# A change to a kernel

A Trainium2 kernel in raw Bass. Each change is traced through the code before it is run; then its result is given, and at the end why.

## The inputs

From the reference program:

~~~python
D_MODEL = 1024
BATCH = 1
SEQ = 256
DEPTH = 1
DEC_BATCH = 1
DEC_SEQ = 1024
PAST_LEN = 128
N_META = 16
RWKV_HEADS = 8
RWKV_HEAD_DIM = 64
RWKV_WIDTH = RWKV_HEADS * RWKV_HEAD_DIM
DIFF_HEADS = 4
DIFF_QK_DIM = 64
DIFF_V_DIM = 2 * DIFF_QK_DIM
DIFF_WIDTH = DIFF_HEADS * DIFF_V_DIM
MIX_WIDTH = RWKV_WIDTH + DIFF_WIDTH
DIFF_QK_WIDTH = DIFF_HEADS * 2 * DIFF_QK_DIM
IN_WIDTH = 3 * RWKV_WIDTH + 2 * DIFF_QK_WIDTH + DIFF_WIDTH
DECAY_LORA = 64
AAA_LORA = 64
GATE_LORA = 160
CONV_WIDTH = 3
ROPE_THETA = 500000.0
ROPE_DIMS = DIFF_QK_DIM // 4
D_FF = -(-8 * D_MODEL // (3 * 256)) * 256
Q_BLOCK = 128
NORM_EPS = 1e-6
GN_EPS = 64e-5
DECAY_SCALE = math.exp(-0.5)
kernel_name = "hymba_rwkv7_diffattn_encoder"
~~~

The reference program's inputs, by name, type and shape:

~~~text
x_prompt: float32 [1, 256, 1024]
x_sample: float32 [1, 1024, 1024]
meta_tokens: float32 [16, 1024]
ln1_g: float32 [1, 1024]
w_in: float32 [1, 1024, 3072]
conv_rkv: float32 [1, 3, 1536]
mix_w: float32 [1, 2, 1024]
mix_a: float32 [1, 2, 1024]
mix_g: float32 [1, 1024]
decay_w0: float32 [1, 2, 512]
decay_w1: float32 [1, 2, 1024, 64]
decay_w2: float32 [1, 2, 64, 512]
aaa_a0: float32 [1, 2, 512]
aaa_a1: float32 [1, 2, 1024, 64]
aaa_a2: float32 [1, 2, 64, 512]
gate_g1: float32 [1, 1024, 160]
gate_g2: float32 [1, 160, 512]
k_k: float32 [1, 512]
k_a: float32 [1, 512]
r_k: float32 [1, 8, 64]
lnx_g: float32 [1, 512]
lnx_b: float32 [1, 512]
q_norm_g: float32 [1, 64]
k_norm_g: float32 [1, 64]
diff_lambdas: float32 [1, 4, 64]
subln_g: float32 [1, 128]
w_out: float32 [1, 1024, 1024]
ln2_g: float32 [1, 1024]
w_gate: float32 [1, 1024, 2816]
w_up: float32 [1, 1024, 2816]
w_down: float32 [1, 2816, 1024]
~~~

## The kernel

This version passes the check below. Parts that the changes do not touch are left out, as marked.

~~~python
import math
from contextlib import ExitStack
import numpy as np
import concourse.bass as bass
from concourse import mybir
from concourse.alu_op_type import AluOpType as ALU
F32 = mybir.dt.float32
F32R = mybir.dt.float32r
ACT = mybir.ActivationFunctionType
AX_X = mybir.AxisListType.X
ds = bass.ds
P = 128
D = 1024
META = 16
LEN_A, LEN_B = META + 256, META + 1024
TOK = LEN_A + LEN_B
# ... lines 17 to 19 left out
OUT_TILES = 10
SPLIT = 5
HALF = SPLIT * P
CH = 64
CH_A, CH_B = -(-LEN_A // CH), -(-LEN_B // CH)
CHUNKS = CH_A + CH_B
PAD_B = CH_A * CH
PTOK = CHUNKS * CH
TT = -(-TOK // P)
RW = 512
FT = RW // P
HEADS = 4
# ... lines 32 to 38 left out
GS = 4
NG = -(-CHUNKS // GS)
UNITS = GS * 2 * FT
# ... lines 42 to 53 left out
def shape_constants():
# ... lines 55 to 63 left out
    for d in range(2):
        before = s[:, None] < t[None, :] if d == 0 else s[:, None] > t[None, :]
# ... lines 66 to 99 left out
PRIMED = 2
class Ctx(ExitStack):
# ... lines 102 to 106 left out
    def ps(self, name, shape=(P, 512)):
        return self.enter_context(self.nc.psum_tensor(f"{self.stage}_{name}", list(shape), F32))
# ... lines 109 to 115 left out
    def prime(self, eng):
        for sem in self.sems:
            eng.sem_inc(sem, PRIMED)
class Chain:
    def __init__(self, eng, sem, base=0):
        self.eng, self.sem, self.base, self.n = eng, sem, base, 0
    def __call__(self, ins):
        self.n += 1
        ins.then_inc(self.sem, 1)
        self.eng.wait_ge(self.sem, PRIMED + self.base + self.n)
# ... lines 126 to 131 left out
        last = nc.tensor.matmul(out[:, w * head.shape[1]:(w + 1) * head.shape[1]], squares[:, w * P:(w + 1) * P], head,
                                start=True, stop=True)
# ... lines 134 to 137 left out
        last = nc.tensor.matmul(out[:, w * P:w * P + tn], values[:, w * P:(w + 1) * P], ident[:, 0:tn],
                                start=True, stop=True)
# ... lines 140 to 147 left out
def norm_in(nc, g):
    with Ctx(nc, "n1") as c:
# ... lines 150 to 154 left out
        small = c.sb("ident", (P, P))
# ... lines 156 to 159 left out
        high, rest = c.sem("high"), c.sem("rest")
        c.callback(c.reset)
        with nc.Block() as block:
            @block.sync
            def _(sp):
                c.prime(sp)
                for lo, hi, sem in GROUPS:
# ... lines 167 to 171 left out
            def _(act):
# ... lines 173 to 178 left out
                nc.scalar.copy(xn[:, 0:1], ss[:, 0:1]).then_inc(squared, 1)
                act.wait_ge(squared, PRIMED + 2)
                nc.scalar.activation(rms[:, :], rstd[:, :], ACT.Sqrt).then_inc(rooted, 1)
                with act.Fori(0, TT) as i:
                    act.wait_ge(taken, PRIMED + i + 1)
                    nc.scalar.copy(g.nh[:, :, ds(i * P, P)], g.nT[:, :, ds(i * P, P)]).then_inc(high, 1)
            @block.vector
            def _(dve):
# ... lines 187 to 193 left out
                def remainder(i):
                    dve.wait_ge(high, PRIMED + i + 1)
                    at = ds(i * P, P)
                    nc.vector.tensor_tensor(g.nl[:, :, at], g.nT[:, :, at], g.nh[:, :, at].bitcast(F32), ALU.subtract
                                            ).then_inc(rest, 1)
# ... lines 199 to 225 left out
def project(nc, g):
    MT = 3072 // P
    CONV = 3 * FT
    with Ctx(nc, "pj") as c:
# ... lines 230 to 236 left out
        copied = [c.sem(f"copied{s}") for s in range(2)]
# ... lines 238 to 241 left out
        line = lambda t: t[:, :, :].rearrange("p k n -> p (k n)")
        STEPS = MT // 2
        c.callback(c.reset)
        with nc.Block() as block:
            @block.sync
            def _(sp):
# ... lines 248 to 252 left out
                def store(i, s, conv):
                    if conv:
                        sp.wait_ge(conved[s], PRIMED + i + 1)
                    else:
                        sp.wait_ge(copied[s], PRIMED + TN * i + TN)
# ... lines 258 to 271 left out
            def _(pe):
                with pe.Fori(0, STEPS) as i:
                    for s in range(2):
                        pe.wait_ge(cut_rest[s], PRIMED + i + 1)
                        for n in range(TN):
                            pe.wait_ge(copied[s], PRIMED + TN * i)
# ... lines 278 to 284 left out
            def _(act):
                def cut_weights(i, s):
                    act.wait_ge(w_in[s], PRIMED + 16 * i + 16)
                    act.wait_ge(done[s], PRIMED + TN * i)
                    nc.scalar.copy(line(w[s][0]), line(packed[s])).then_inc(cut_high[s], 1)
                def copy_out(i, s):
                    act.wait_ge(stored[s], PRIMED + 16 * i)
                    for n in range(TN):
                        act.wait_ge(done[s], PRIMED + TN * i + n + 1)
                        nc.scalar.copy(raw[s][:, CUTS[n]:CUTS[n + 1]], acc[s][n][:, 0:CUTS[n + 1] - CUTS[n]]
                                       ).then_inc(copied[s], 1)
# ... lines 296 to 304 left out
            def _(dve):
# ... lines 306 to 311 left out
                with dve.Fori(0, CONV // 2) as i:
                    chained = Chain(dve, chain, i * 6)
                    for s in range(2):
                        dve.wait_ge(copied[s], PRIMED + TN * i + TN)
# ... lines 316 to 334 left out
def lora_in(nc, g):
    CASES = [("mix_w", 0), ("mix_a", 0), ("mix_w", 1), ("mix_a", 1), ("mix_g", 0)]
    ORDER = [4, 0, 1, 2, 3]
    with Ctx(nc, "lo") as c:
# ... lines 339 to 343 left out
        loaded, mixed_s, copied, chain = c.sem("loaded"), c.sem("mixed_s"), c.sem("copied"), c.sem("chain")
# ... lines 345 to 349 left out
        with nc.Block() as block:
            @block.sync
            def _(sp):
                c.prime(sp)
                sp.dma_start(w[:, :, :], g.lora1).then_inc(loaded, 16)
                sp.wait_ge(copied, PRIMED + 5)
# ... lines 356 to 360 left out
            def _(pool):
                for t in (g.hid, hidg):
                    nc.gpsimd.memset(t[:, :, LEN_A:PAD_B], 0.0)
                    nc.gpsimd.memset(t[:, :, PAD_B + LEN_B:PTOK], 0.0).then_inc(zeroed, 1)
            @block.vector
            def _(dve):
                nT = g.nT
                tile = lambda t, k: t[:, ds(k, 1), 0:TOK].rearrange("p a t -> p (a t)")
                def difference(k):
                    chained = Chain(dve, chain, 2 * k)
                    d, x = tile(delta, k), tile(nT, k)
                    for lo, ln, _p in SEQS:
                        hi = lo + ln
# ... lines 374 to 379 left out
                for turn, m in enumerate(ORDER):
                    mix, d = CASES[m]
                    with dve.Fori(0, KT // 2) as i:
                        for s in range(2):
                            if turn == 0:
                                difference(2 * i + s)
                            dve.wait_ge(used[s], PRIMED + turn * (KT // 2) + i)
# ... lines 387 to 391 left out
            def _(pe):
                pe.wait_ge(loaded, PRIMED + 16)
                for turn, m in enumerate(ORDER):
                    lo, wd = cols[m]
                    if turn:
                        pe.wait_ge(copied, PRIMED + turn)
                    for k in range(KT):
                        pe.wait_ge(mixed_s, PRIMED + turn * KT + k + 1)
# ... lines 400 to 409 left out
            def _(act):
                for turn, m in enumerate(ORDER):
                    act.wait_ge(used[1], PRIMED + (turn + 1) * (KT // 2))
                    wd = cols[m][1]
# ... lines 414 to 424 left out
                    last.then_inc(copied, 1)
def prep(nc, g):
    with Ctx(nc, "pr") as c:
# ... lines 428 to 430 left out
        heads, head_sum, ident = c.sb("heads", (P, P)), c.sb("head_sum", (P, 2)), c.sb("ident", (P, P))
# ... lines 432 to 437 left out
        st = c.sb("st", (P, 2, 2 * TT))
# ... lines 439 to 446 left out
        sig_w, sig_a, summed, exped = c.sem("sig_w"), c.sem("sig_a"), c.sem("summed"), c.sem("exped")
# ... lines 448 to 451 left out
        with nc.Block() as block:
            @block.sync
            def _(sp):
# ... lines 455 to 457 left out
                sp.dma_start(ident[:, :], g.small_of("ident")).then_inc(consts, 16)
# ... lines 459 to 461 left out
                def load(f):
# ... lines 463 to 465 left out
                    for n, t in enumerate((k, r, v)):
                        for a, ln, p in SEQS:
                            row = ((1, 0, 2)[n] * FT + f) * P
                            sp.dma_start(t[s][:, p:p + ln], g.proj[row:row + P, a:a + ln]).then_inc(loaded[s], 16)
# ... lines 470 to 488 left out
            def _(pe):
                def product(ps, lhsT, rhs, sem):
                    for lo in range(0, PTOK, 512):
                        hi = min(lo + 512, PTOK)
# ... lines 493 to 498 left out
                def spread_norms(f):
                    pe.wait_ge(rows, PRIMED + f + 1)
                    pe.wait_ge(sig_a, PRIMED + 2 * f)
                    spread(nc, psa, q, ident, PTOK).then_inc(spreads, 1)
# ... lines 503 to 524 left out
            def _(act):
# ... lines 526 to 529 left out
                def root(f):
                    act.wait_ge(floored, PRIMED + f + 1)
                    nc.scalar.activation(st[:, 0, :], st[:, 0, :], ACT.Sqrt).then_inc(rooted, 1)
                def to_rows(f):
                    act.wait_ge(inverted, PRIMED + f + 1)
                    nc.scalar.copy(q[:, :].rearrange("p (a b) -> p a b", b=HD), by_rows(st[:, 1, :], 2)).then_inc(rows, 1)
# ... lines 536 to 538 left out
                for f in range(FT):
# ... lines 540 to 548 left out
                    for d in range(2):
                        nc.scalar.copy(sx[d][:, :, 4, :], chunked(v[f % 2])).then_inc(vcopied, 1)
                    if ahead:
                        square(f + 1)
                    for d in range(2):
# ... lines 554 to 557 left out
                        nc.scalar.activation(e1[:, :], cs[d][:, :], ACT.Exp, scale=-DECAY).then_inc(exped, 1)
                        nc.scalar.activation(ex[d][:, :], ex[d][:, :], ACT.Exp, scale=-DECAY).then_inc(exped, 1)
                        nc.scalar.activation(cs[d][:, :], cs[d][:, :], ACT.Exp, scale=DECAY).then_inc(exped, 1)
# ... lines 561 to 564 left out
            def _(dve):
                def floor(f):
                    dve.wait_ge(sums, PRIMED + f + 1)
                    nc.vector.tensor_scalar(st[:, 0, :], psq[:, 0:2 * TT], 1e-24, None, ALU.max).then_inc(floored, 1)
                def invert(f):
                    dve.wait_ge(rooted, PRIMED + f + 1)
                    nc.vector.reciprocal(st[:, 1, :], st[:, 0, :]).then_inc(inverted, 1)
# ... lines 572 to 575 left out
                for f in range(FT):
# ... lines 577 to 608 left out
                    for d in range(2):
                        dve.wait_ge(exped, PRIMED + 6 * f + 3 * d + 3)
# ... lines 611 to 630 left out
def solve_in(nc, g):
    VSETS = -(-FT * CHUNKS // UNITS)
    with Ctx(nc, "si") as c:
# ... lines 634 to 650 left out
        with nc.Block() as block:
# ... lines 652 to 684 left out
            def _(pe):
                mm = nc.tensor.matmul
                pe.wait_ge(consts, 16)
                for grp in range(NG):
# ... lines 689 to 692 left out
                    for n in steps_of(grp):
                        for d in range(2):
                            for f in range(FT):
                                at = ((n % GS * 2 + d) * FT + f) * CH
# ... lines 697 to 729 left out
            def _(dve):
                for grp in range(NG):
                    dve.wait_ge(diag_copied, grp + 1)
                    nc.vector.transpose(g.at[:, grp, :, :], diag[grp % 2][:, :, :].rearrange("p u c -> p c u")).then_inc(turned, 1)
                for k in range(VSETS):
                    q0, q1 = k * UNITS, min((k + 1) * UNITS, FT * CHUNKS)
# ... lines 736 to 745 left out
    for lo in range(0, NG, PAIR):
# ... lines 747 to 755 left out
def solve_out(nc, g):
    with Ctx(nc, "so") as c:
# ... lines 758 to 768 left out
        with nc.Block() as block:
# ... lines 770 to 800 left out
            def _(pe):
                mm = nc.tensor.matmul
# ... lines 803 to 855 left out
def chunks(nc, g):
    J, W, LAST = FT, FT * CH, CHUNKS - 1
    with Ctx(nc, "ch") as c:
# ... lines 859 to 884 left out
        both = (0, 1)
# ... lines 886 to 889 left out
        with nc.Block() as block:
            @block.sync
            def _(sp):
# ... lines 893 to 916 left out
                def load_v(lo, hi, sem):
                    sp.dma_start(vt[:, :, lo:hi, :].rearrange("p f c t -> p f (c t)"),
                                 v_in[:, :, lo:hi, :].rearrange("p f c t -> p f (c t)")).then_inc(sem, 16)
# ... lines 920 to 941 left out
            def _(pe):
                mm = nc.tensor.matmul
                TILES = ((0, 0), (0, 1), (1, 0), (1, 1))
                def v_of(d, n, x, j):
                    at = chunk_at(d, n)
# ... lines 947 to 1005 left out
                def s_step(n):
# ... lines 1007 to 1010 left out
                    for j in range(J):
# ... lines 1012 to 1018 left out
                        for x, d in TILES:
                            last[d] = mm(seq_ps[d][HALVES[x ^ d], cols], by_b[d][n % 2][HALVES[x], j, 1, :], ust[d][HALVES[x], j, :],
# ... lines 1021 to 1023 left out
                def y_step(n):
# ... lines 1025 to 1031 left out
                    for j in range(J):
                        to = lambda x, d: k_ps[d][HALVES[x ^ d], j // 2, Y + j % 2 * CH:Y + (j % 2 + 1) * CH]
                        for x, d in TILES:
                            mm(to(x, d), v_of(d, n, x, j), by_k[d][n % 2][HALVES[x], j, 1, :],
                               start=True, stop=False)
                        for x, d in TILES:
                            mm(to(x, d), state[d][n % 2][HALVES[x], j, :], ra_of(d, n, x, j, 1),
                               start=False, stop=False)
                        for x, d in TILES:
                            last[d] = mm(to(x, d), ust[d][HALVES[x], j, :], by_b[d][n % 2][HALVES[x], j, 0, :],
# ... lines 1042 to 1062 left out
            def _(act):
                copy = nc.scalar.copy
                def keep_b(d, n):
                    act.wait_ge(b_ready[d], n + 1)
                    copy(flat(bst[d][:, :, :]), seq_ps[d][:, 0:W]).then_inc(b_copied[d], 1)
                def keep_u(d, n):
                    act.wait_ge(u_ready[d], n + 1)
                    copy(flat(ust[d][:, :, :]), seq_ps[d][:, W:2 * W]).then_inc(u_copied[d], 1)
                def keep_y(d, n):
# ... lines 1072 to 1074 left out
                    copy(ys[d][n % 2][:, :, :].rearrange("p (a j) t -> p a (j t)", a=2), k_ps[d][:, :, Y:Y + 2 * CH]
# ... lines 1076 to 1082 left out
            def _(dve):
# ... lines 1084 to 1114 left out
                for slot in range(3):
                    for d in both:
                        nc.vector.tensor_copy(ops[d][slot][:, :, 4, :], wide(mask["same"], 1, (P, J, CH))).then_inc(filled, 1)
# ... lines 1118 to 1139 left out
def mix_out(nc, g):
    with Ctx(nc, "mo") as c:
# ... lines 1142 to 1144 left out
        st = c.sb("st", (P, 2, 2 * TT))
        heads, head_mean, ident = c.sb("heads", (P, P)), c.sb("head_mean", (P, 2)), c.sb("ident", (P, P))
        hidg, w2 = c.sb("hidg", (P, 2, PTOK)), c.sb("w2", (P, 2, RW))
        psa, psb, psq = c.ps("psa", (P, 3 * 512)), c.ps("psb", (P, 3 * 512)), c.ps("psq")
# ... lines 1149 to 1156 left out
        with nc.Block() as block:
            @block.sync
            def _(sp):
                c.prime(sp)
                for t, name in ((heads, "heads"), (head_mean, "head_mean"), (ident, "ident")):
# ... lines 1162 to 1171 left out
                for f in range(FT):
                    sp.wait_ge(done, PRIMED + f + 1)
                    for a, ln, p in SEQS:
                        real = a - (META if a == 0 else 2 * META) + META
                        sp.dma_start(g.mix[f * P:(f + 1) * P, real:real + ln - META], y1[f][:, p + META:p + ln]
# ... lines 1177 to 1179 left out
            def _(pe):
                def mean(f):
                    pe.wait_ge(added, PRIMED + f + 1)
                    pe.wait_ge(scaled, PRIMED + f - 1)
                    for lo, hi in pieces:
                        last = nc.tensor.matmul(psa[:, lo:hi], heads[:, :], y0[f][:, lo:hi], start=True, stop=True)
# ... lines 1186 to 1194 left out
                for f in range(FT):
                    pe.wait_ge(done, PRIMED + f)
                    for lo, hi in pieces:
                        nc.tensor.matmul(psb[:, lo:hi], w2[:, 0, f * P:(f + 1) * P], hidg[:, 0, lo:hi],
                                         start=True, stop=False)
                        last = nc.tensor.matmul(psb[:, lo:hi], w2[0:GL - P, 1, f * P:(f + 1) * P],
                                                hidg[0:GL - P, 1, lo:hi], start=False, stop=True)
# ... lines 1202 to 1206 left out
                    spread(nc, psa, rows, ident, PTOK).then_inc(spreads, 1)
# ... lines 1208 to 1210 left out
            def _(act):
                for f in range(FT):
# ... lines 1213 to 1217 left out
                    nc.scalar.activation(rows[:, :].rearrange("p (a b) -> p a b", b=HD), by_rows(st[:, 1, :], 2),
                                         ACT.Sqrt).then_inc(rooted, 1)
            @block.vector
            def _(dve):
# ... lines 1222 to 1227 left out
                def inverse(f):
                    dve.wait_ge(sums, PRIMED + f + 1)
                    nc.vector.tensor_scalar(st[:, 0, :], psq[:, 0:2 * TT], 64e-5, None, ALU.add).then_inc(spreads_var, 1)
                    dve.wait_ge(spreads_var, PRIMED + f + 1)
                    dve.wait_ge(rooted, PRIMED + f)
                    nc.vector.reciprocal(st[:, 1, :], st[:, 0, :]).then_inc(inverted, 1)
# ... lines 1234 to 1251 left out
def attention_in(nc, g):
    with Ctx(nc, "ai") as c:
# ... lines 1254 to 1256 left out
        st = [c.sb(f"st{s}", (P, 2, 2 * TT)) for s in range(2)]
        rows = [c.sb(f"rows{s}", (P, TT * P)) for s in range(2)]
        cos, sin = c.sb("cos", (P, TOK)), c.sb("sin", (P, TOK))
        heads, swap, ident = c.sb("heads", (P, 2)), c.sb("swap", (P, P)), c.sb("ident", (P, P))
        psn, psr, psq = c.ps("psn", (P, 3 * 512)), c.ps("psr", (P, 3 * 512)), c.ps("psq")
# ... lines 1262 to 1268 left out
        with nc.Block() as block:
            @block.sync
            def _(sp):
                c.prime(sp)
                for t, name in ((heads, "head_mean"), (swap, "swap"), (ident, "ident")):
# ... lines 1274 to 1287 left out
            def _(pool):
                for x in range(2):
                    nc.gpsimd.memset(g.qx[(1 - x) * HD:(2 - x) * HD, :, x, :], 0.0).then_inc(zeroed, 1)
            @block.scalar
            def _(act):
# ... lines 1293 to 1297 left out
                def root(t, s):
                    act.wait_ge(inverted, PRIMED + t + 1)
                    act.wait_ge(spreads, PRIMED + t - 1)
                    nc.scalar.activation(rows[s][:, :].rearrange("p (a b) -> p a b", b=HD), by_rows(st[s][:, 1, :], 2),
                                         ACT.Sqrt).then_inc(rooted, 1)
                def place(i, s, which):
                    t = 2 * i + s
                    act.wait_ge(roped, PRIMED + t + 1)
                    if which == 0:
                        for x in range(2):
                            rows = slice(x * HD, (x + 1) * HD)
                            last = nc.scalar.activation(g.qx[rows, ds(t, 1), x, :].rearrange("p a t -> p (a t)"),
# ... lines 1310 to 1321 left out
                for which, lo, hi in ((0, 0, 2), (1, 2, 3)):
                    with act.Fori(lo, hi) as i:
# ... lines 1324 to 1328 left out
            def _(pe):
# ... lines 1330 to 1334 left out
                def tile(i, s, ahead=True):
# ... lines 1336 to 1338 left out
                    spread(nc, psn, rows[s], ident, TOK).then_inc(spreads, 1)
# ... lines 1340 to 1343 left out
                    for lo in range(0, TOK, 512):
                        hi = min(lo + 512, TOK)
                        last = nc.tensor.matmul(psr[:, lo:hi], swap[:, :], nrm[s][:, lo:hi], start=True, stop=True)
# ... lines 1347 to 1356 left out
                with pe.Fori(0, HEADS // 2) as i:
                    for s, ps in enumerate((psn, psr)):
                        pe.wait_ge(v_loaded[s], PRIMED + 16 * i + 16)
                        pe.wait_ge(v_copied, PRIMED + 2 * i + s - 1 if s else PRIMED + 2 * i)
                        for w, (t0, tn) in enumerate(VTILES):
                            last = nc.tensor.transpose(ps[0:tn, w * P:(w + 1) * P],
                                                       raw[s][:, t0:t0 + tn], ident[:, :])
                        last.then_inc(v_turned, 1)
            @block.vector
            def _(dve):
# ... lines 1367 to 1369 left out
                def inverse(t, s):
                    dve.wait_ge(sums, PRIMED + t + 1)
                    dve.wait_ge(rooted, PRIMED + t - 1)
                    nc.vector.tensor_scalar(st[s][:, 0, :], psq[:, 0:2 * TT], 1e-6, None, ALU.add).then_inc(meaned, 1)
                    dve.wait_ge(meaned, PRIMED + t + 1)
                    nc.vector.reciprocal(st[s][:, 1, :], st[s][:, 0, :]).then_inc(inverted, 1)
                def tile(i, s, which, ahead=True):
# ... lines 1377 to 1390 left out
                    out = (rot[s][:, :] if which == 0 else
                           g.kr[:, ds(t - HEADS, 1), :].rearrange("p a t -> p (a t)"))
                    nc.vector.tensor_tensor(out, nrm[s][:, :], rot[s][:, :], ALU.add).then_inc(roped, 1)
                inverse(0, 0)
                for which, lo, hi in ((0, 0, 2), (1, 2, 3)):
                    with dve.Fori(lo, hi) as i:
                        for s in range(2):
                            tile(i, s, which)
                tile(3, 0, 1)
                tile(3, 1, 1, ahead=False)
                with dve.Fori(0, HEADS // 2) as i:
                    for s, ps in enumerate((psn, psr)):
                        h = 2 * i + s
                        dve.wait_ge(v_turned, PRIMED + h + 1)
                        for w0, w1, rows in VRUNS:
                            last = nc.vector.tensor_copy(g.vt[0:rows, ds(h, 1), w0:w1, :].rearrange("p a w t -> p (a w t)"),
                                                         ps[0:rows, w0 * P:w1 * P])
                        last.then_inc(v_copied, 1)
def attention(nc, g):
    units = []
    v0 = 0
    for a, ln, _p in SEQS:
        pieces = -(-ln // P)
        units += [(a + t, a, ln, v0) for t in range(META, ln, P)]
        v0 += pieces
    NU = len(units)
    assert NU == OUT_TILES
    with Ctx(nc, "at") as c:
        ident = c.sb("ident", (P, P))
        pr = [[c.sb(f"pr{s}{x}", (P, LEN_B)) for x in range(2)] for s in range(2)]
        amT = [c.sb(f"amT{s}", (P, 9, P)) for s in range(2)]
        st = [c.sb(f"st{s}", (P, 2, 4)) for s in range(2)]
        lam = c.sb("lam", (P, 4 * HD))
        lams = c.sb("lams", (P, 4))
# ... lines 1425 to 1443 stand in the diff
            if b < 2:
# ... lines 1445 to 1467 stand in the diff
            def _(sp):
                c.prime(sp)
                sp.dma_start(ident[:, :], g.small_of("ident")).then_inc(consts, 16)
                sp.dma_start(lam[:, :], g.lambdas.partition_broadcast(P)).then_inc(consts, 16)
                sp.wait_ge(solved, PRIMED + 1)
                sp.dma_start(g.inverses, inverses[:, :, :, :].rearrange("p a i j -> p (a i j)")).then_inc(solved, 16)
                sp.wait_ge(solved, PRIMED + 17)
            @block.gpsimd
            def _(pool):
                pool.wait_ge(solve_chain, PRIMED)
                substitute(nc, pool, g.at, inverses, solve_tmp, solve_chain)
                pool.sem_inc(solved, 1)
            @block.tensor
            def _(pe):
                pe.wait_ge(consts, PRIMED + 32)
                mm = nc.tensor.matmul
                def score(h, u, x):
# ... lines 1485 to 1503 stand in the diff
                    nk = -(-ln // P)
# ... lines 1505 to 1511 stand in the diff
                    if b == batches[u] - 1:
                        last.then_inc(outs, 1)
                for h in range(HEADS):
# ... lines 1515 to 1529 stand in the diff
                nc.scalar.activation(lams[:, 0:2], lams[:, 0:2], ACT.Exp).then_inc(lamb, 1)
# ... lines 1531 to 1537 stand in the diff
                    if b == 0:
                        act.wait_ge(outs, PRIMED + NU * h + u - 1)
                    copy_batch(nc.scalar.copy, u, b).then_inc(act_copied, 1)
                def out_of(h, u):
                    act.wait_ge(outs, PRIMED + NU * h + u + 1)
                    nc.scalar.copy(g.o_rows[:, ds(h, 1), u, :].rearrange("p a e -> p (a e)"), pO[:, out_cols(u)]
# ... lines 1544 to 1555 stand in the diff
                            out_of(h, u - 1)
            @block.vector
            def _(dve):
                LINKS = 2 * NU
                dve.wait_ge(consts, PRIMED + 32)
                pre = Chain(dve, chain)
                for x in range(2):
                    pre(nc.vector.tensor_tensor(lam[:, 2 * x * HD:(2 * x + 1) * HD], lam[:, 2 * x * HD:(2 * x + 1) * HD],
                                                lam[:, (2 * x + 1) * HD:(2 * x + 2) * HD], ALU.mult))
                    pre(nc.vector.reduce_sum(lams[:, x:x + 1], lam[:, 2 * x * HD:(2 * x + 1) * HD], AX_X))
                pre(nc.vector.tensor_copy(lams[:, 3:4], lams[:, 0:1]))
                nc.vector.tensor_copy(lams[:, 2:3], lams[:, 1:2]).then_inc(lamb, 1)
                dve.wait_ge(lamb, PRIMED + 2)
                pre(nc.vector.tensor_tensor(lams[:, 2:3], lams[:, 1:2], lams[:, 0:1], ALU.subtract))
                pre(nc.vector.tensor_scalar(lams[:, 3:4], lams[:, 2:3], -LAMBDA_INIT, None, ALU.add))
                PRE = pre.n
# ... lines 1572 to 1578 stand in the diff
                        ln = units[u][2]
                        s = st[u % 2]
                        for x in range(2):
                            dve.wait_ge(exped[x], PRIMED + NU * h + u + 1)
                        chained(nc.vector.reciprocal(s[:, 1, 2:3], s[:, 1, 1:2]))
                        chained(nc.vector.tensor_scalar(s[:, 1, 3:4], s[:, 1, 2:3], lams[:, 3:4], row_sum(h, u, 0),
                                                        ALU.mult, ALU.mult))
                        p0, p1 = pr[u % 2][0][:, 0:ln], pr[u % 2][1][:, 0:ln]
                        nc.vector.scalar_tensor_tensor(out=p0, in0=p1, scalar=s[:, 1, 3:4], in1=p0,
                                                       op0=ALU.mult, op1=ALU.add).then_inc(diffed, 1)
                    def tail(u):
                        dve.wait_ge(turned, PRIMED + NB * h + bat0[u] + 3)
                        copy_batch(nc.vector.tensor_copy, u, 2).then_inc(tail_copied, 1)
                    for u in range(NU + 1):
                        if u:
                            difference(u - 1)
                        if u < NU:
                            largest(h, u, 0)
                            largest(h, u, 1)
                        if u and by_dve[u - 1]:
                            tail(u - 1)
def attention_out(nc, g):
    NU = OUT_TILES
    with Ctx(nc, "ao") as c:
        sq = [c.sb(f"sq{s}", (P, NU, P)) for s in range(2)]
        st = c.sb("st", (P, HEADS, 3, NU))
        oT = [c.sb(f"oT{s}", (P, NU * P)) for s in range(2)]
        ident, sg = c.sb("ident", (P, P)), c.sb("sg", (P, 1))
        turn_ps = [c.ps(f"turn_ps{s}", (P, 3 * 512)) for s in range(2)]
        consts, gained = c.sem("consts"), c.sem("gained")
        stored = [c.sem(f"stored{s}") for s in range(2)]
        squared, summed, floored, inverted, rooted, scaled, turned, kept = (
            c.sem(n) for n in ("squared", "summed", "floored", "inverted", "rooted", "scaled", "turned", "kept"))
        c.callback(c.reset)
        with nc.Block() as block:
            @block.sync
            def _(sp):
                sp.dma_start(ident[:, :], g.small_of("ident")).then_inc(consts, 16)
# ... lines 1617 to 1622 left out
            def _(act):
# ... lines 1624 to 1627 left out
                def root(h):
                    act.wait_ge(inverted, h + 1)
                    nc.scalar.activation(st[:, h, 2, :], st[:, h, 1, :], ACT.Sqrt).then_inc(rooted, 1)
                def keep(h):
# ... lines 1632 to 1634 left out
                    nc.scalar.activation(oT[h % 2][:, :], turn_ps[h % 2][:, 0:NU * P], ACT.Copy, scale=sg[:, 0:1]
# ... lines 1636 to 1647 left out
            def _(pe):
                pe.wait_ge(consts, 16)
                for h in range(HEADS):
# ... lines 1651 to 1653 left out
                    for u in range(NU):
                        last = nc.tensor.transpose(turn_ps[h % 2][:, u * P:(u + 1) * P], g.o_rows[:, h, u, :], ident[:, :])
                    last.then_inc(turned, 1)
            @block.vector
            def _(dve):
                nc.vector.tensor_scalar(sg[:, :], cut(g.par_sb, PCOLS["subln_g"], 1), 1.0 - LAMBDA_INIT, None, ALU.mult
                                        ).then_inc(gained, 1)
                def sum_up(h):
                    dve.wait_ge(squared, h + 1)
                    nc.vector.reduce_sum(st[:, h, 0, :], sq[h % 2][:, :, :], AX_X)
                    nc.vector.scalar_tensor_tensor(out=st[:, h, 1, :], in0=g.z0[:, h, :], scalar=1e-6, in1=g.z0[:, h, :],
                                                   op0=ALU.mult, op1=ALU.mult).then_inc(summed, 1)
                    dve.wait_ge(summed, h + 1)
                    nc.vector.scalar_tensor_tensor(out=st[:, h, 0, :], in0=st[:, h, 0, :], scalar=1 / P, in1=st[:, h, 1, :],
                                                   op0=ALU.mult, op1=ALU.add).then_inc(floored, 1)
                    dve.wait_ge(floored, h + 1)
                    nc.vector.reciprocal(st[:, h, 1, :], st[:, h, 0, :]).then_inc(inverted, 1)
                def scale(h):
                    dve.wait_ge(rooted, h + 1)
                    nc.vector.tensor_tensor(g.o_rows[:, h], g.o_rows[:, h], wide(st[:, h, 2, :], 2, (P, NU, P)), ALU.mult
# ... lines 1674 to 1679 left out
def out_project(nc, g):
    with Ctx(nc, "op") as c:
        w = c.sb("w", (P, KT, D))
        ident = c.sb("ident", (P, P))
# ... lines 1684 to 1686 left out
        st = c.sb("st", (P, 4))
        n2 = c.sb("n2", (P, KT, HALF))
        acc = [c.ps(f"acc{s}", (P, 2, 512)) for s in range(2)]
        tp = c.ps("tp", (P, 2, 512))
# ... lines 1691 to 1700 left out
        with nc.Block() as block:
            @block.sync
            def _(sp):
                c.prime(sp)
                def weights_half(b):
                    cols = slice(b * 512, (b + 1) * 512)
                    sp.dma_start(w[:, :, cols], g.w_out[:, cols].rearrange("(k p) n -> p k n", p=P)
                                 ).then_inc(half_loaded[b], 16)
                sp.dma_start(ident[:, :], g.small_of("ident")).then_inc(weights, 16)
                weights_half(0)
                def load(i, s, t, skipped, stores=None):
                    at = t * P + skipped
# ... lines 1713 to 1719 left out
                    sp.dma_start(x[s][:, :], g.x[ds(at, P), :]).then_inc(loaded[s], 16)
# ... lines 1721 to 1737 left out
            def _(pe):
# ... lines 1739 to 1750 left out
                def turn(t):
                    pe.wait_ge(scaled, PRIMED + t + 1)
                    pe.wait_ge(taken, PRIMED + t)
                    for k in range(KT):
                        last = nc.tensor.transpose(tp[:, k // 4, (k % 4) * P:(k % 4 + 1) * P],
                                                   xn[:, k * P:(k + 1) * P], ident[:, :])
                    last.then_inc(turned, 1)
                product(0, 0, 0, first=True)
                with pe.Fori(0, PAIRS - 1) as i:
                    product(i, 1, 2 * i + 1)
                    turn(2 * i)
                    product(i + 1, 0, 2 * i + 2)
                    turn(2 * i + 1)
                product(PAIRS - 1, 1, OUT_TILES - 1)
                turn(OUT_TILES - 2)
                turn(OUT_TILES - 1)
            @block.scalar
            def _(act):
                def high(t):
                    act.wait_ge(taken, PRIMED + t + 1)
                    nc.scalar.copy(g.nh[:, :, ds(t * P, P)], n2[:, :, ds(t * P, P)]).then_inc(n_high, 1)
                def tile(i, s, t):
                    act.wait_ge(added, PRIMED + t + 1)
                    act.wait_ge(turned, PRIMED + t)
                    nc.scalar.activation(xn[:, :], x[s][:, :], ACT.Square, accum_out=st[:, 0:1]).then_inc(squared, 1)
                    act.wait_ge(chain[s], PRIMED + 2 * i + 1)
                    nc.scalar.activation(st[:, 2:3], st[:, 1:2], ACT.Sqrt).then_inc(rooted, 1)
# ... lines 1778 to 1789 left out
            def _(dve):
                def rest(t):
                    dve.wait_ge(n_high, PRIMED + t + 1)
                    at = ds(t * P, P)
                    nc.vector.tensor_tensor(g.nl[:, :, at], n2[:, :, at], g.nh[:, :, at].bitcast(F32), ALU.subtract
                                            ).then_inc(n_rest, 1)
                def tile(i, s, t, half):
# ... lines 1797 to 1802 left out
                    nc.vector.tensor_scalar(st[:, 1:2], st[:, 0:1], 1.0 / D, 1e-6, ALU.mult, ALU.add
# ... lines 1804 to 1806 left out
                    chained(nc.vector.reciprocal(st[:, 3:4], st[:, 2:3]))
                    nc.vector.tensor_scalar(xn[:, :], x[s][:, :], st[:, 3:4], None, ALU.mult).then_inc(scaled, 1)
# ... lines 1809 to 1815 left out
                    if not half:
                        rest(t)
# ... lines 1818 to 1825 left out
def ffn(nc, g):
# ... lines 1827 to 1830 left out
    with Ctx(nc, "ff") as c:
# ... lines 1832 to 1837 left out
        bank = [c.ps(f"acc{b}") for b in range(8)]
# ... lines 1839 to 1854 left out
        with nc.Block() as block:
            @block.sync
            def _(sp):
                c.prime(sp)
                def up_weights(half, m):
                    for y, src in enumerate((g.w_gate, g.w_up)):
                        sp.wait_ge(cut_low[y], PRIMED + turn_of(half, m))
                        sp.dma_start(raw[y][:, :], src[ds(m, 1)].rearrange("a p k n -> (a p) (k n)")
# ... lines 1863 to 1868 left out
                def residual(half, b, t):
                    turn = 2 * half + b
                    sp.wait_ge(stored[t], PRIMED + 16 * turn)
# ... lines 1872 to 1911 left out
            def _(pe):
                def up(half, i):
                    for s in range(2):
                        m = 2 * i + s
                        for y, (banks, sem) in enumerate(((gate_ps[s], gated), (up_ps[s], upped))):
                            pe.wait_ge(cut_low[y], PRIMED + turn_of(half, m) + 1)
                            pe.wait_ge(multiplied, PRIMED + half * FFT + m - 1)
                            for n in range(2):
                                cols = slice(n * CW, (n + 1) * CW)
                                for k in range(KT):
                                    ks = slice(k * P, (k + 1) * P)
# ... lines 1923 to 1927 left out
                def down(half, r):
                    s, b, rr = r % 2, r // ROUNDS, r % ROUNDS
                    pe.wait_ge(cut_low[s], PRIMED + down_turn(half, r) + 1)
                    for kk in range(2):
                        k = 2 * rr + kk
                        cols = slice(kk * WIDE_COLS, (kk + 1) * WIDE_COLS)
                        for t in range(SPLIT):
# ... lines 1935 to 1942 left out
                            tok = slice(t * P, (t + 1) * P)
# ... lines 1944 to 1958 left out
            def _(act):
# ... lines 1960 to 1965 left out
                def cut(s, turn):
                    act.wait_ge(loaded[s], PRIMED + 16 * turn + 16)
                    nc.scalar.copy(high[s][:, :], raw[s][:, :]).then_inc(cut_high[s], 1)
                def tile(half, m, s, last=False):
# ... lines 1970 to 1976 left out
                    nc.scalar.copy(hh[:, ds(m, 1), :].rearrange("p a t -> p (a t)"), gate[:, :]).then_inc(h_high, 1)
                    cut(1, turn_of(half, m) + 1)
                def next_n(k):
                    act.wait_ge(n_loaded[k % 2], PRIMED + 16 * (k // 2) + 16)
                    nc.scalar.copy(g.nh[:, k, :], n2[k % 2][:, :]).then_inc(n_high, 1)
# ... lines 1982 to 1999 left out
            def _(dve):
                def rest(s, turn):
                    dve.wait_ge(cut_high[s], PRIMED + turn + 1)
# ... lines 2003 to 2020 left out
                def add(half, b, t):
                    turn = 2 * half + b
                    dve.wait_ge(downed, PRIMED + turn * SPLIT + t + 1)
                    dve.wait_ge(rows[t], PRIMED + 16 * turn + 16)
# ... lines 2025 to 2047 left out
class Tensors:
# ... lines 2049 to 2066 left out
    def small_of(self, name):
        lo, wd = SCOLS[name]
# ... lines 2069 to 2097 left out
                g.at = solve.sb("at", (P, NG, BLK, BLK))
                solve_in(nc, g)
                with Ctx(nc, "heads") as kept:
                    g.qx, g.kr = kept.sb("qx", (P, HEADS, 2, TOK)), kept.sb("kr", (P, HEADS, TOK))
# ... lines 2102 to 2115 left out
def laid_out(inputs):
# ... lines 2117 to 2131 left out
    tiles = lambda w: np.ascontiguousarray(w.reshape(w.shape[0] // P, P, w.shape[1] // P, P).transpose(2, 1, 0, 3))
# ... lines 2133 to 2156 left out
~~~

## The check

Each version is built for the chip and then run in the instruction-level simulator with its race detector on. The run must end, and the outputs must be finite and agree with the reference within bounds. A version can fail by a data race, a semaphore race, a deadlock, NaN or inf, wrong values, a read of memory that it has not written, or a refusal by the build. The simulator fills memory that was never written with NaN and refuses most reads of bytes that still belong to an earlier tile.

## Change 1, to the kernel above

~~~diff
--- before.py
+++ after.py
@@ -1425,19 +1425,19 @@
         solve_tmp = c.sb("solve_tmp", (P, 2, BLK * BLK // 4))
         inverses = c.sb("inverses", (P, NG, BLK, BLK))
         solve_chain, solved = c.sem("solve_chain"), c.sem("solved")
-        pS = [c.ps("pS0", (P, 3, 512)), c.ps("pS1", (P, 3, 512))]
+        pS = [c.ps(f"pS{x}", (P, 3 * 512)) for x in range(2)]
         pT, pO = c.ps("pT"), c.ps("pO")
         consts, chain, lamb = c.sem("consts"), c.sem("chain"), c.sem("lamb")
         two = lambda name: [c.sem(f"{name}0"), c.sem(f"{name}1")]
         scores, maxed, exped = two("scores"), two("maxed"), two("exped")
         diffed, outs, ocopied = c.sem("diffed"), c.sem("outs"), c.sem("ocopied")
         turned, act_copied, tail_copied = c.sem("turned"), c.sem("act_copied"), c.sem("tail_copied")
-        batches = [-(-(-(-u[2] // P)) // 4) for u in units]
+        tiles_of = [[range(0, 4), range(4, 7), range(7, 9)] if u[2] == LEN_B else [range(0, 3)] for u in units]
+        batches = [len(x) for x in tiles_of]
         by_act = [min(n, 2) for n in batches]
         by_dve = [n - a for n, a in zip(batches, by_act)]
         NB, NA, ND = sum(batches), sum(by_act), sum(by_dve)
         bat0, act0, dve0 = ([sum(x[:u]) for u in range(NU)] for x in (batches, by_act, by_dve))
-        line = lambda t: t[:, :, :].rearrange("p a b -> p (a b)")
         row_sum = lambda h, u, x: (st[u % 2][:, 1, 1:2] if x else g.z0[:, ds(h, 1), u:u + 1].rearrange("p a u -> p (a u)"))
         out_cols = lambda u: slice(u % 2 * P, (u % 2 + 1) * P)
         def copied(eng, h, u, b):
@@ -1445,23 +1445,18 @@
                 eng.wait_ge(act_copied, PRIMED + NA * h + act0[u] + b + 1)
             else:
                 eng.wait_ge(tail_copied, PRIMED + ND * h + dve0[u] + 1)
-        def pT_free(eng, h, u, b):
-            if b:
-                copied(eng, h, u, b - 1)
-            elif u:
-                copied(eng, h, u - 1, batches[u - 1] - 1)
-            else:
-                eng.wait_ge(tail_copied, PRIMED + ND * h)
-                eng.wait_ge(act_copied, PRIMED + NA * h)
+        def turned_tile(b, w):
+            return pS[0][:, 2 * 512 + (w - 3) * P:2 * 512 + (w - 2) * P] if b == 1 else pT[:, w % 7 * P:(w % 7 + 1) * P]
         def copy_batch(copy, u, b):
-            a, ln = units[u][1:3]
-            w0, w1 = 4 * b, min(4 * b + 4, -(-ln // P))
-            full = min(w1, ln // P)
-            if full > w0:
-                last = copy(amT[u % 2][:, w0:full, :], pT[:, :].rearrange("p (w t) -> p w t", w=4)[:, 0:full - w0, :])
-            if full < w1:
+            ln = units[u][2]
+            tiles = tiles_of[u][b]
+            full = min(tiles.stop, ln // P)
+            src = pS[0][:, 2 * 512 + P:3 * 512] if b == 1 else pT[:, :]
+            n = full - tiles.start
+            last = copy(amT[u % 2][:, tiles.start:full, :], src[:, 0:n * P].rearrange("p (w t) -> p w t", w=n))
+            if full < tiles.stop:
                 kn = ln - full * P
-                last = copy(amT[u % 2][0:kn, full, :], pT[0:kn, (full % 4) * P:(full % 4 + 1) * P])
+                last = copy(amT[u % 2][0:kn, full, :], turned_tile(b, full)[0:kn, :])
             return last
         with nc.Block() as block:
             @block.sync
@@ -1485,19 +1480,19 @@
                     q0, a, ln, v0 = units[u]
                     pe.wait_ge(exped[x], PRIMED + NU * h + u)
                     for lo in range(0, ln, 512):
-                        wd = min(512, ln - lo)
-                        last = mm(pS[x][:, lo // 512, 0:wd], g.qx[:, h, x, q0:q0 + P], g.kr[:, h, a + lo:a + lo + wd],
+                        hi = min(lo + 512, ln)
+                        last = mm(pS[x][:, lo:hi], g.qx[:, h, x, q0:q0 + P], g.kr[:, h, a + lo:a + hi],
                                   start=True, stop=True)
                     last.then_inc(scores[x], 1)
                 def turn(h, u, b):
                     q0, a, ln, v0 = units[u]
                     if b == 0:
                         pe.wait_ge(diffed, PRIMED + NU * h + u + 1)
-                    pT_free(pe, h, u, b)
-                    for w in range(4 * b, min(4 * b + 4, -(-ln // P))):
+                    if b == 1 and u + 1 < NU:
+                        pe.wait_ge(exped[0], PRIMED + NU * h + u + 2)
+                    for w in tiles_of[u][b]:
                         kn = min(P, ln - w * P)
-                        last = nc.tensor.transpose(pT[0:kn, (w % 4) * P:(w % 4 + 1) * P],
-                                                   pr[u % 2][0][:, w * P:w * P + kn], ident[:, :])
+                        last = nc.tensor.transpose(turned_tile(b, w)[0:kn, :], pr[u % 2][0][:, w * P:w * P + kn], ident[:, :])
                     last.then_inc(turned, 1)
                 def times_v(h, u, b):
                     q0, a, ln, v0 = units[u]
@@ -1505,7 +1500,7 @@
                     if b == 0:
                         pe.wait_ge(ocopied, PRIMED + NU * h + u - 1)
                     copied(pe, h, u, b)
-                    for w in range(4 * b, min(4 * b + 4, nk)):
+                    for w in tiles_of[u][b]:
                         kn = min(P, ln - w * P)
                         last = mm(pO[:, out_cols(u)], amT[u % 2][0:kn, w, :], g.vt[0:kn, h, v0 + w, :],
                                   start=(w == 0), stop=(w == nk - 1))
@@ -1515,15 +1510,14 @@
                     for u in range(NU + 1):
                         if u < NU:
                             score(h, u, 0)
-                        if u:
-                            turn(h, u - 1, 0)
-                        if u < NU:
                             score(h, u, 1)
                         if u:
-                            for b in range(1, batches[u - 1]):
+                            for b in range(min(2, batches[u - 1])):
                                 turn(h, u - 1, b)
-                                times_v(h, u - 1, b - 1)
-                            times_v(h, u - 1, batches[u - 1] - 1)
+                            for b in range(batches[u - 1]):
+                                times_v(h, u - 1, b)
+                                if b == 0 and batches[u - 1] > 2:
+                                    turn(h, u - 1, 2)
             @block.scalar
             def _(act):
                 act.wait_ge(lamb, PRIMED + 1)
@@ -1531,7 +1525,7 @@
                 def exp(h, u, x):
                     ln = units[u][2]
                     act.wait_ge(maxed[x], PRIMED + NU * h + u + 1)
-                    nc.scalar.activation(pr[u % 2][x][:, 0:ln], line(pS[x])[:, 0:ln], ACT.Exp,
+                    nc.scalar.activation(pr[u % 2][x][:, 0:ln], pS[x][:, 0:ln], ACT.Exp,
                                          bias=st[u % 2][:, x, 0:1], accum_out=row_sum(h, u, x)).then_inc(exped[x], 1)
                 def turn_copy(h, u, b):
                     act.wait_ge(turned, PRIMED + NB * h + bat0[u] + b + 1)
@@ -1544,12 +1538,11 @@
                                    ).then_inc(ocopied, 1)
                 with act.Fori(0, HEADS) as h:
                     for u in range(NU + 1):
-                        if u:
-                            turn_copy(h, u - 1, 0)
                         if u < NU:
                             exp(h, u, 0)
-                        if u and by_act[u - 1] > 1:
-                            turn_copy(h, u - 1, 1)
+                        if u:
+                            for b in range(by_act[u - 1]):
+                                turn_copy(h, u - 1, b)
                         if u < NU:
                             exp(h, u, 1)
                         if u:
@@ -1572,7 +1565,7 @@
                 def largest(h, u, x):
                     ln = units[u][2]
                     dve.wait_ge(scores[x], PRIMED + NU * h + u + 1)
-                    nc.vector.reduce_max(st[u % 2][:, x, 0:1], line(pS[x])[:, 0:ln], AX_X, negate=True).then_inc(maxed[x], 1)
+                    nc.vector.reduce_max(st[u % 2][:, x, 0:1], pS[x][:, 0:ln], AX_X, negate=True).then_inc(maxed[x], 1)
                 with dve.Fori(0, HEADS) as h:
                     chained = Chain(dve, chain, h * LINKS + PRE)
                     def difference(u):
~~~

### Trace

1. The hunks, in order.
- Hunk 1: `pS` changes from (P, 3, 512) to (P, 3 * 512), same banks. `tiles_of` is new, `batches` comes from it, `line` is deleted.
- Hunk 2: `pT_free` is removed. `turned_tile` sends batch 1 into `pS[0]` and the others into `pT`. `copy_batch` is rewritten.
- Hunk 3: `score` uses flat columns. `turn` drops `pT_free` and gains an `exped[0]` wait for b == 1.
- Hunk 4: `times_v` iterates `tiles_of`.
- Hunk 5: PE order becomes both scores, turns 0 and 1, `times_v` 0, turn 2, `times_v` 1 and 2.
- Hunks 6 and 7: `exp` reads the flat tensor. ACT order becomes exp 0, turn copies, exp 1.
- Hunk 8: `reduce_max` reads the flat tensor.

2. Shapes. `LEN_A` = 272 and `LEN_B` = 1040. Units from 272: t = 16, 144, so two. Units from 1040: t = 16 to 912, so eight. NU = 10, as `OUT_TILES`. Long units have 9 tiles, split 4, 3, 2. Short ones have 3 tiles, in one batch. The old counts were ceil(9/4) = 3 and ceil(3/4) = 1, so NB, NA, ND and every `bat0`, `act0`, `dve0` keep their values (NB = 26, NA = 18, ND = 8).

3. Banks. `pS` takes 3 + 3, `pT` 1 and `pO` 1, eight in all. The score pieces are 0:512, 512:1024 and 1024:1040, each in one bank. `line` has no remaining use in the attention lines: both readers now slice `pS[x]`. The deleted name closes.

4. Addresses of the turned tiles. For b = 1, w = 4, 5, 6 give `pS[0]` columns 1152, 1280, 1408, ending at 1536: bank 2 of `pS0`, clear of score columns 1024:1040. For b = 0, w % 7 is 0 to 3, so `pT` 0:512. For b = 2, w = 7 gives 0 and w = 8 gives column 128. Every transpose output stays in one bank.

5. `copy_batch`. Long, b = 0: full = min(4, 8) = 4, n = 4. b = 1: full = 7, n = 3, source 1152:1536, no tail. b = 2: full = 8, n = 1, source `pT` 0:128 into tile 7; then kn = 16 and `turned_tile(2, 8)[0:16]` is column 128. Short: full = 2, n = 2, then tile 2 at column 256 with 16 rows. Each reads what the matching `turn` wrote. ACT and DVE may read PSUM, and the destination is SBUF.

6. Can the batch 1 transposes hit bank 2 of `pS0` while another engine reads it? Take unit 4 in PE iteration u = 5. `score(h, 5, 0)` has filled bank 2. DVE reads it in `largest(5, 0)`, then ACT in `exp(5, 0)` after `maxed[0]`. `turn(h, 4, 1)` waits `exped[0]` >= PRIMED + NU*h + 6, which is exactly the increment of `exp(5, 0)`, and that follows DVE's read. For unit 9 there is no such wait and no newer score. `turn(9, 0)` waited for `diffed` of unit 9, whose DVE link waited for both `exped`. Both readers are finished.

7. The other side: does `score(h, 6, 0)` overwrite bank 2 while ACT copies batch 1 of unit 4? Before leaving iteration 5, PE runs `times_v(h, 4, 1)`, whose `copied` waits on `act_copied` for b = 1. PE reaches the next score afterwards. DVE's `largest(6, 0)` waits for that score, so it cannot meet the ACT copy in the bank either. At the head boundary, iteration u = 10 does the same for unit 9.

8. Waits that went with `pT_free`. It guarded `pT` against the previous copy. Turn 2 now comes after `times_v(.., 0)`, which waits `act_copied` for b = 0. The next unit's turn 0 comes after the previous unit's last `times_v`, which waited `tail_copied` (long) or `act_copied` (short). At unit 0 of head 1, unit 9's last `times_v` waited for tail 8. The DVE read and the PE write of `pT` therefore never overlap, and each removed wait has its substitute.

9. `exp(u, 0)` now comes ahead of `turn_copy(u-1, 0)`. Does it overwrite `pr[u % 2][0]` while PE still transposes unit u-2 from it? ACT iteration u-1 ends with `out_of(h, u - 2)`, which waits `outs` for unit u-2. That is incremented by the last `times_v`, later on PE than all three turns, and MATMULs complete in program order per the Trainium skill's TensorE page. ACT is strict FIFO. At head boundaries, unit 8's output copy precedes `exp(h+1, 0, 0)` and unit 9's precedes `exp(h+1, 1, 0)`. `pr[..][1]` is covered too, since `diffed` of u-2 precedes those turns.

10. `pO` is one bank with two column halves. The `ocopied` wait in `times_v(u')` covers only unit u'-2. Could `out_of(u'-1)` read the bank as PE writes it? `copied(pe, h, u', 0)` needs `turn_copy(u', 0)`, which ACT issues in iteration u'+1, after `out_of(u'-1)` in iteration u'. The new ACT order keeps that. The Trainium skill's PSUM page makes disjoint columns of one bank collide, so this order is needed, and it is there.

11. Written bits. Scores and transposes do not accumulate. The `pO` group starts at w = 0 and stays open across turn 2, but turn 2 writes `pT`, another bank, so no `first_mm` clears the open group.

12. `amT`. ACT's b = 0 copy waits `outs` >= NU*h + u - 1, unit u-2 finished, and b = 1 follows it. DVE's tail waits for the third `turned` of its unit, which PE issues after `times_v` of u-2. No write meets an older read.

13. Cycle search, iteration 5. PE scores for unit 5 need `exp(4, 0)` and `exp(4, 1)`, both in ACT iteration 4. DVE `difference(4)` needs the same. `largest(5, 0)` and `largest(5, 1)` need scores issued before any turn. ACT `exp(5, 0)` needs `maxed[0]` only. PE turn 0 needs `diffed`, turn 1 needs `exp(5, 0)`. ACT copies 0 and 1 follow, then `exp(5, 1)` on a `maxed[1]` already due. PE `times_v` 0, turn 2, `times_v` 1; DVE `tail(4)` comes after `largest(5, 1)` and needs turn 2; `times_v` 2 needs the tail. `out_of(4)` comes last. ACT iteration 4 in turn needs only PE iteration 4, so the order is well founded. First trip u = 0: scores, maxima and exps only. Iterations 1 and 2 have one batch, so `min(2, 1)` gives one turn. Last trip u = 10: `difference(9)`, turns, copies, tail. No cycle appears.

14. Weighing. Column maps, counters and both sides of every shared bank agree. The riskiest new access is the transpose of tiles 4 to 6 into bank 2 of `pS0`, closed by `pe.wait_ge(exped[0], PRIMED + NU * h + u + 2)` before it and by the `copied` wait in `times_v` of batch 1 after it. The forecast is a pass.

Verdict before the run: it passes the check (chance of passing: 93 in 100).

### Result

The version passed the check.

## Why change 1 passed

A near version failed with a data race:

~~~text
PsumBankConflict: PSUM bank conflict (core 0): DVE READ(at_pS) and the earlier PE WRITE(at_pS) both use PSUM bank 2, partitions 0-31, and nothing orders them: the earlier instruction is PE instruction #2898 and engine DVE is only synchronized with PE instructions through #2897.
Prior Instruction I-3873 :  PE Matmult wait:S[at_exped1]>=4 out=[dt.float32@at_pS_set+1520:[[2560, 128], [1, 16]]] in=[dt.float32@heads_kr_set+272:[[5248, 128], [1, 16]], dt.float32@heads_qx_set+1600:[[10496, 128], [1, 128]]] start_tensor_calc=True stop_tensor_calc=True tile_size=(128, 128) tile_position=(0, 0) 
[cut]
~~~

From that version to this one (the hunks that bear on the fault; one other is left out):

~~~diff
--- before.py
+++ after.py
@@ -1426,6 +1426,6 @@
         inverses = c.sb("inverses", (P, NG, BLK, BLK))
         solve_chain, solved = c.sem("solve_chain"), c.sem("solved")
-        pS = c.ps("pS", (P, 5 * 512))
-        pT, pO = [c.ps(f"pT{s}") for s in range(2)], c.ps("pO")
+        pS = [c.ps(f"pS{x}", (P, 3 * 512)) for x in range(2)]
+        pT, pO = c.ps("pT"), c.ps("pO")
         consts, chain, lamb = c.sem("consts"), c.sem("chain"), c.sem("lamb")
         two = lambda name: [c.sem(f"{name}0"), c.sem(f"{name}1")]
@@ -1433,20 +1433,10 @@
         diffed, outs, ocopied = c.sem("diffed"), c.sem("outs"), c.sem("ocopied")
         turned, act_copied, tail_copied = c.sem("turned"), c.sem("act_copied"), c.sem("tail_copied")
-        batches = [-(-(-(-u[2] // P)) // 4) for u in units]
+        tiles_of = [[range(0, 4), range(4, 7), range(7, 9)] if u[2] == LEN_B else [range(0, 3)] for u in units]
+        batches = [len(x) for x in tiles_of]
         by_act = [min(n, 2) for n in batches]
         by_dve = [n - a for n, a in zip(batches, by_act)]
         NB, NA, ND = sum(batches), sum(by_act), sum(by_dve)
         bat0, act0, dve0 = ([sum(x[:u]) for u in range(NU)] for x in (batches, by_act, by_dve))
-        rest = LEN_B % 512
-        def score_cols(u, x):
-            ln = units[u][2]
-            lo = 0 if x == 0 else (3 * 512 if ln <= 512 else 3 * 512 - rest)
-            return slice(lo, lo + ln)
-        def score_pieces(u, x):
-            ln = units[u][2]
-            if ln <= 512:
-                return [(0, ln)]
-            cuts = [0, 512, 1024, ln] if x == 0 else [0, rest, rest + 512, ln]
-            return list(zip(cuts, cuts[1:]))
         row_sum = lambda h, u, x: (st[u % 2][:, 1, 1:2] if x else g.z0[:, ds(h, 1), u:u + 1].rearrange("p a u -> p (a u)"))
         out_cols = lambda u: slice(u % 2 * P, (u % 2 + 1) * P)
@@ -1456,25 +1446,16 @@
             else:
                 eng.wait_ge(tail_copied, PRIMED + ND * h + dve0[u] + 1)
-        def slot(u, b):
-            return b % 2
-        def pT_free(eng, h, u, b):
-            if b == 2:
-                copied(eng, h, u, 0)
-            elif u == 0:
-                eng.wait_ge(act_copied, PRIMED + NA * h)
-                eng.wait_ge(tail_copied, PRIMED + ND * h)
-            else:
-                for before in range(batches[u - 1]):
-                    if before % 2 == b:
-                        copied(eng, h, u - 1, before)
+        def turned_tile(b, w):
+            return pS[0][:, 2 * 512 + (w - 3) * P:2 * 512 + (w - 2) * P] if b == 1 else pT[:, w % 7 * P:(w % 7 + 1) * P]
         def copy_batch(copy, u, b):
-            a, ln = units[u][1:3]
-            w0, w1 = 4 * b, min(4 * b + 4, -(-ln // P))
-            full = min(w1, ln // P)
-            if full > w0:
-                last = copy(amT[u % 2][:, w0:full, :], pT[slot(u, b)][:, :].rearrange("p (w t) -> p w t", w=4)[:, 0:full - w0, :])
-            if full < w1:
+            ln = units[u][2]
+            tiles = tiles_of[u][b]
+            full = min(tiles.stop, ln // P)
+            src = pS[0][:, 2 * 512 + P:3 * 512] if b == 1 else pT[:, :]
+            n = full - tiles.start
+            last = copy(amT[u % 2][:, tiles.start:full, :], src[:, 0:n * P].rearrange("p (w t) -> p w t", w=n))
+            if full < tiles.stop:
                 kn = ln - full * P
-                last = copy(amT[u % 2][0:kn, full, :], pT[slot(u, b)][0:kn, (full % 4) * P:(full % 4 + 1) * P])
+                last = copy(amT[u % 2][0:kn, full, :], turned_tile(b, full)[0:kn, :])
             return last
         with nc.Block() as block:
@@ -1499,7 +1480,7 @@
                     q0, a, ln, v0 = units[u]
                     pe.wait_ge(exped[x], PRIMED + NU * h + u)
-                    at = score_cols(u, x).start
-                    for lo, hi in score_pieces(u, x):
-                        last = mm(pS[:, at + lo:at + hi], g.qx[:, h, x, q0:q0 + P], g.kr[:, h, a + lo:a + hi],
+                    for lo in range(0, ln, 512):
+                        hi = min(lo + 512, ln)
+                        last = mm(pS[x][:, lo:hi], g.qx[:, h, x, q0:q0 + P], g.kr[:, h, a + lo:a + hi],
                                   start=True, stop=True)
                     last.then_inc(scores[x], 1)
@@ -1508,9 +1489,9 @@
                     if b == 0:
                         pe.wait_ge(diffed, PRIMED + NU * h + u + 1)
-                    pT_free(pe, h, u, b)
-                    for w in range(4 * b, min(4 * b + 4, -(-ln // P))):
+                    if b == 1 and u + 1 < NU:
+                        pe.wait_ge(exped[0], PRIMED + NU * h + u + 2)
+                    for w in tiles_of[u][b]:
                         kn = min(P, ln - w * P)
-                        last = nc.tensor.transpose(pT[slot(u, b)][0:kn, (w % 4) * P:(w % 4 + 1) * P],
-                                                   pr[u % 2][0][:, w * P:w * P + kn], ident[:, :])
+                        last = nc.tensor.transpose(turned_tile(b, w)[0:kn, :], pr[u % 2][0][:, w * P:w * P + kn], ident[:, :])
                     last.then_inc(turned, 1)
                 def times_v(h, u, b):
@@ -1545,5 +1526,5 @@
                     ln = units[u][2]
                     act.wait_ge(maxed[x], PRIMED + NU * h + u + 1)
-                    nc.scalar.activation(pr[u % 2][x][:, 0:ln], pS[:, score_cols(u, x)], ACT.Exp,
+                    nc.scalar.activation(pr[u % 2][x][:, 0:ln], pS[x][:, 0:ln], ACT.Exp,
                                          bias=st[u % 2][:, x, 0:1], accum_out=row_sum(h, u, x)).then_inc(exped[x], 1)
                 def turn_copy(h, u, b):
@@ -1585,5 +1566,5 @@
                     ln = units[u][2]
                     dve.wait_ge(scores[x], PRIMED + NU * h + u + 1)
-                    nc.vector.reduce_max(st[u % 2][:, x, 0:1], pS[:, score_cols(u, x)], AX_X, negate=True).then_inc(maxed[x], 1)
+                    nc.vector.reduce_max(st[u % 2][:, x, 0:1], pS[x][:, 0:ln], AX_X, negate=True).then_inc(maxed[x], 1)
                 with dve.Fori(0, HEADS) as h:
                     chained = Chain(dve, chain, h * LINKS + PRE)
~~~

The easiest place to break is bank 2 of `pS0`, which holds score columns 1024:1040 and, at 1152:1536, the transposed tiles 4 to 6. DVE and ACT read the scores there while PE runs on. `pe.wait_ge(exped[0], PRIMED + NU * h + u + 2)` holds the transposes until `exp(u + 1, 0)`, itself behind DVE's maximum through `maxed[0]`. Afterwards, `copied` in `times_v` for batch 1 holds the next score until ACT has copied the tiles.

The near version shows what separate tensors prevent. One `pS` of five banks put x = 0 at 0:1040 and x = 1 at `3 * 512 - rest` = 1520, so bank 2 held both. The message names PE's 16-column write at `at_pS_set+1520`, waiting only `S[at_exped1]>=4` (PRIMED + 2, so head 0, unit 2, the first long one). DVE is synchronized through #2897, and the write is #2898. The DVE read is likely `largest(h, 2, 0)` over 0:1040. Disjoint columns did not help: the message goes by bank and partitions, as does the PSUM page's bank × quadrant rule.

Here `pS = [c.ps(f"pS{x}", (P, 3 * 512)) for x in range(2)]` gives each score its own three banks, so `score(h, u, 1)` cannot touch the bank `largest(h, u, 0)` reads.

On a chip. No chip run of this version is shown, and a pass in the simulator leaves that open.

The trace in hindsight. The forecast was right. Steps 6 and 7 decided it, testing both sides of bank 2 of `pS0`; step 3's 3 + 3 banks already exclude the near version's conflict, though it does not spell out that pairing.

Step 13 is false in "ACT iteration 4 in turn needs only PE iteration 4": `exp` also waits `act.wait_ge(maxed[x], ...)`, which DVE increments. The acyclic order still stands, since `largest(4, x)` waits only on PE's scores for unit 4, after `difference(3)`, whose `exped` waits ACT met in its iteration 3.

The pass agrees with the removed `pT_free` waits having substitutes (step 8), `pO` ordering (step 10) and the absence of a cycle in the simulator.

To carry over. When score or transpose results are repacked into PSUM tensors, list per bank, not per column, which engine writes or reads it at each moment, and find the wait that orders each pair of engines.
